# A change to a kernel

A Trainium2 kernel in Tile. Each change is traced through the code before it is run; then its result is given, and at the end why.

## The inputs

From the reference program:

~~~python
D_MODEL = 1024
BATCH = 1
SEQ = 2048
DEPTH = 1
CHUNK = 64
N_META = 16
D_MIX = D_MODEL
HEAD_DIM = 64
LRU_WIDTH = D_MIX // 4
LRU_HEADS = LRU_WIDTH // HEAD_DIM
CONV_A = 4
LRU_C = 8.0
FOX_WIDTH = D_MIX // 2
FOX_HEADS = FOX_WIDTH // HEAD_DIM
Q_BLOCK = 128
RWKV_WIDTH = D_MIX - LRU_WIDTH - FOX_WIDTH
RWKV_HEADS = RWKV_WIDTH // HEAD_DIM
W_RANK = 64
A_RANK = 64
G_RANK = 128
V_RANK = 32
GN_EPS = 64e-5
A_COLS = 2 * LRU_WIDTH
B_COLS = 3 * FOX_WIDTH + FOX_HEADS
C_COLS = 3 * RWKV_WIDTH + W_RANK + A_RANK + G_RANK
D_IN = A_COLS + B_COLS + C_COLS
C_SPLITS = (RWKV_WIDTH, 2 * RWKV_WIDTH, 3 * RWKV_WIDTH, 3 * RWKV_WIDTH + W_RANK, 3 * RWKV_WIDTH + W_RANK + A_RANK)
D_FF = 2816
CONV_F = 3
EPS = 1e-6
kernel_name = "hybrid_lru_fox_rwkv7_stream_block"
~~~

The reference program's inputs, by name, type and shape:

~~~text
x: float32 [1, 2048, 1024]
meta_tokens: float32 [16, 1024]
norm_mix_pre: float32 [1, 1024]
norm_mix_post: float32 [1, 1024]
norm_ffn_pre: float32 [1, 1024]
norm_ffn_post: float32 [1, 1024]
w_in: float32 [1, 1024, 3080]
w_out: float32 [1, 1024, 1024]
lru_conv_w: float32 [1, 4, 256]
lru_conv_b: float32 [1, 256]
lru_gate_a_w: float32 [1, 4, 64, 64]
lru_gate_a_b: float32 [1, 256]
lru_gate_x_w: float32 [1, 4, 64, 64]
lru_gate_x_b: float32 [1, 256]
lru_lambda: float32 [1, 256]
fox_f_bias: float32 [1, 8]
rwkv_mu: float32 [1, 1024]
rwkv_w0: float32 [1, 256]
rwkv_w_up: float32 [1, 64, 256]
rwkv_a0: float32 [1, 256]
rwkv_a_up: float32 [1, 64, 256]
rwkv_g_up: float32 [1, 128, 256]
rwkv_v0: float32 [0, 256]
rwkv_v_down: float32 [0, 256, 32]
rwkv_v_up: float32 [0, 32, 256]
rwkv_k_k: float32 [1, 256]
rwkv_k_a: float32 [1, 256]
rwkv_r_k: float32 [1, 4, 64]
rwkv_ln_w: float32 [1, 256]
rwkv_ln_b: float32 [1, 256]
ffn_up: float32 [1, 1024, 5632]
ffn_conv: float32 [1, 3, 5632]
ffn_down: float32 [1, 2816, 1024]
~~~

## The kernel

This version passes the check below. Parts that the changes do not touch are left out, as marked.

~~~python
from contextlib import ExitStack, nullcontext
import concourse.bass as bass
import concourse.tile as tile
from concourse import mybir
from concourse.masks import make_identity
from concourse._compat import with_exitstack
F32 = mybir.dt.float32
F32R = mybir.dt.float32r
BF16 = mybir.dt.bfloat16
I32 = mybir.dt.int32
AF = mybir.ActivationFunctionType
ALU = mybir.AluOpType
# ... lines 13 to 15 left out
P = 128
D = 1024
KD = D // P
META = 16
SEQ = 2048
# ... lines 21 to 26 left out
NFF = FF // P
class Core:
    def __init__(self, tc, ctx):
        self.tc = tc
        self.nc = tc.nc
        self.ctx = ctx
        self.uid = 0
        nc = self.nc
        self.const = ctx.enter_context(tc.tile_pool(name="const", bufs=1))
        self.ident = self.const.tile([P, P], F32, name="ident")
# ... lines 37 to 43 stand in the diff
        return f"{s}_{self.uid}"
    def evac(self, out, src):
        self.flip ^= 1
        if self.flip:
            self.acted = self.nc.scalar.activation(out, src, AF.Copy)
        else:
            self.nc.vector.tensor_copy(out, src)
    def row_bcast(self, vec, name):
        n = vec.shape[0]
        t = self.const.tile([P, n], F32, name=name)
        self.nc.sync.dma_start(t[:], vec.rearrange("(o n) -> o n", o=1).broadcast_to([P, n]))
        return t
RSQRT_SEED = float(0x5F3759DF)
def rsqrt(nc, y, x, t, each=None):
    stt = nc.vector.scalar_tensor_tensor
    nc.vector.tensor_scalar(y.bitcast(I32), x.bitcast(I32), -0.5, RSQRT_SEED, op0=ALU.mult, op1=ALU.add)
    for i in range(3):
        stt(t, y, -0.5, y, op0=ALU.mult, op1=ALU.mult)
        nc.vector.tensor_tensor(t, t, x, op=ALU.mult)
        if each is not None and i == 2:
# ... lines 64 to 88 left out
def rstd_of(core, v, src, width, junk):
    ss = v[:, 4:5]
    if core.root:
        half = width // 2
        sums = ss, v[:, 5:6]
        for i, acc in enumerate(sums):
            cs = slice(half * i, half * i + half)
            core.nc.scalar.activation(junk[:, cs], src[:, cs], AF.Square, accum_out=acc)
        return rstd_root(core, v, sums, width)
    core.nc.scalar.activation(junk, src, AF.Square, accum_out=ss)
    if core.power is not None:
        ms, y = v[:, 0:1], v[:, 2:3]
        core.nc.vector.tensor_scalar(ms, ss, 1.0 / width, EPS, op0=ALU.mult, op1=ALU.add)
# ... lines 102 to 111 stand in the diff
        rs = rstd_of(core, v[:rows], xt[:rows], D, junk[:rows])
    nc.vector.scalar_tensor_tensor(xt[:rows], xt[:rows], rs, gain[:rows], op0=ALU.mult, op1=ALU.mult)
    transpose_split(core, psum, xt, rows, pieces)
def transpose_split(core, psum, xt, rows, pieces):
    nc = core.nc
    for k0 in range(0, KD, 4):
        ps = psum.tile([P, 4, P], F32, tag="mm", name=core.n("pst"))
        for k in range(4):
            nc.tensor.transpose(
                ps[:, k, :rows], xt[:rows, (k0 + k) * P : (k0 + k + 1) * P], core.ident[:rows, :rows]
            )
# ... lines 123 to 130 stand in the diff
    load_parts(core, raws, src, hi[:], lo[:])
    return hi, lo
def load_parts(core, raws, src, hi, lo, behind=()):
    pool, tag, bufs = raws
    raw = pool.tile(list(hi.shape), F32, tag=tag, name=core.n("raw"), bufs=bufs)
    core.loaded = core.nc.sync.dma_start(raw[:], src)
    with ExitStack() as order:
        for ins in behind:
            order.enter_context(core.tc.issue_after(ins.ins))
        core.rounded = core.nc.scalar.activation(hi, raw[:], AF.Copy)
    core.nc.vector.tensor_tensor(lo, raw[:], hi, op=ALU.subtract)
# ... lines 142 to 145 left out
def w_in_tokens(part):
    tiles = [(0, META)] + [(META + P * i, P) for i in range(SEQ // P)]
    cuts = ((0, 4, 7), (7, 10, 13), (13, 15, 17))[part]
    return [tiles[a:e] for a, e in zip(cuts, cuts[1:])]
def w_in_norm(core, pools, psum, x, meta, gain, part):
    blocks = []
    for b, tl in enumerate(w_in_tokens(part)):
        t0 = tl[0][0]
        n = sum(r for _, r in tl)
        hi = pools["xn"].tile([P, KD, n], F32R, tag=f"xh{b}", name=core.n("xh"))
        lo = pools["xn"].tile([P, KD, n], F32R, tag=f"xl{b}", name=core.n("xl"))
        blocks.append((t0, n, tl, hi, lo))
    def tile(block, s, rows):
        t0, _, _, hi, lo = block
        src = meta if s < META else x[s - META : s - META + rows, :]
        late = part == 1 and (s, rows) not in blocks[0][2][:2]
        after = (lambda: core.tc.issue_after(core.rounded.ins)) if late else nullcontext
        norm_transpose(core, pools, psum, src, rows, gain, [(hi, lo, s - t0, 0, rows)], after)
    core.unturned = []
    for block in blocks:
        for s, rows in block[2]:
            if part == 0 and block is blocks[1]:
                core.unturned.append((block, s, rows))
            else:
                tile(block, s, rows)
    core.turn_tile = lambda: tile(*core.unturned.pop(0))
# ... lines 172 to 184 stand in the diff
        core.turns += part == 2
        pl, tags = (pools["nt"], ("nt_x", "nt_x")) if core.turns % 4 > 1 else (pools["w"], ("wh", "wl"))
        pair = [pl.tile([P, KD, P], F32R, tag=tag, name=core.n(s)) for s, tag in zip(("wh", "wl"), tags)]
    for t, kept in zip(pair, w_in_kept(scr, c0)):
        t = t[:].rearrange("p k c -> p (k c)").bitcast(F32)
        core.loaded = core.nc.sync.dma_start(*((kept, t) if part == 0 else (t, kept)))
    return pair
def w_in_step(core, pools, psum, weights, block, kind, c0, scr):
    nc = core.nc
    wh, wl = weights
    st = pools["st"]
    t0, n, tl, hi, lo = block
    ps = psum.tile([P, 512], F32, tag="mm", name=core.n("psp"))
    for k in range(KD):
        mm3(nc, ps[:, :n], wh[:, k], wl[:, k], hi[:, k], lo[:, k], k == 0, k == KD - 1)
    if kind in ("q", "k"):
        sc = 0.125 if kind == "q" else 1.0
        r0 = c0 - (512 if kind == "q" else 1024)
        oh = st.tile([P, 400], F32R, tag="sth", name=core.n("sth"))
        ol = st.tile([P, 400], F32R, tag="stl", name=core.n("stl"))
        core.acted = nc.scalar.activation(oh[:, :n], ps[:, :n], AF.Copy, scale=sc)
        nc.vector.scalar_tensor_tensor(ol[:, :n], ps[:, :n], sc, oh[:, :n], op0=ALU.mult, op1=ALU.subtract)
        nc.sync.dma_start(scr[kind + "h"][r0 : r0 + P, t0 : t0 + n], oh[:, :n].bitcast(F32))
        nc.sync.dma_start(scr[kind + "l"][r0 : r0 + P, t0 : t0 + n], ol[:, :n].bitcast(F32))
# ... lines 209 to 211 left out
    if kind != "v":
        r0 = c0 if kind == "a" else c0 - 2056 + A_ROWS
# ... lines 214 to 218 left out
        for i, (s, rows) in enumerate(tl):
# ... lines 220 to 234 left out
def w_in_gate(core, pools, psum, w_in, blocks, scr, part):
    nc = core.nc
    c0 = 2048
    home, tag = ("w", "wh") if part else ("us", "us")
    w = pools[home].tile([P, KD, P], F32R, tag=tag, name=core.n("fw"))
    flat, kept = w[:].rearrange("p k c -> p (k c)").bitcast(F32), w_in_kept(scr, 3 * D)[0]
    if part == 0:
        raw = pools["st"].tile([P, KD, 8], F32, tag="stv", name=core.n("fraw"))
        nc.sync.dma_start(raw[:], w_in[:, c0 : c0 + 8].rearrange("(k p) c -> p k c", p=P))
        nc.vector.memset(w[:].bitcast(F32), 0.0)
        nc.scalar.activation(w[:, :, 0:8], raw[:], AF.Copy)
        nc.vector.tensor_tensor(w[:, :, 32:40], raw[:], w[:, :, 0:8], op=ALU.subtract)
# ... lines 247 to 249 left out
    def products(t0, n, tl, hi, lo):
        ps = psum.tile([P, 512], F32, tag="mm", name=core.n("psf"))
        for k in range(KD):
            nc.tensor.matmul(ps[:, :n], w[:, k], hi[:, k], start=k == 0, stop=False)
            nc.tensor.matmul(ps[:, :n], w[:, k], lo[:, k], start=False, stop=k == KD - 1)
        a = pools["st"].tile([8, 400], F32, tag="sth", name=core.n("fa"))
        nc.scalar.activation(a[:, :n], ps[32:40, :n], AF.Copy)
# ... lines 257 to 260 left out
def w_in_part(core, pools, psum, w_in, blocks, scr, part):
    gate = w_in_gate(core, pools, psum, w_in, blocks, scr, part)
    units = [("c", 2056 + P * i) for i in range(8)] + [("a", P * i) for i in range(4)]
    units += [(s, c + P * i) for s, c in (("k", 1024), ("v", 1536), ("q", 512)) for i in range(4)]
    waiting = [None]
    def step(*args):
        after = w_in_step(core, pools, psum, *args, scr)
        if waiting[0]:
            waiting[0]()
        waiting[0] = after
# ... lines 271 to 277 stand in the diff
            gate(*block)
            yield i > 0
            for w, kind, c0 in firsts:
                step(w, block, kind, c0)
                if i == 0:
                    core.turn_tile()
                yield i > 0
            while core.unturned:
                core.turn_tile()
        del units[:2]
# ... lines 288 to 292 left out
    for kind, c0 in units[:-2]:
        w = w_in_weights(core, pools, w_in, c0, scr, part)
        for block in blocks:
            step(w, block, kind, c0)
            yield block is blocks[-1]
    last = [(w_in_weights(core, pools, w_in, c0, scr, part), kind, c0) for kind, c0 in units[-2:]]
    for block in blocks:
        for w, kind, c0 in last:
            step(w, block, kind, c0)
            yield kind == "q" and c0 == last[-1][2]
def scratch(tc, ctx, core):
    dr = ctx.enter_context(tc.tile_pool(name="scr", bufs=1, space=DRAM))
    scr = {
# ... lines 306 to 312 left out
        "mix": dr.tile([D, T], F32, name="scr_mix"),
        "h": dr.tile([T, D], F32, name="scr_h"),
        "ff": dr.tile([FF, SEQ], F32, name="scr_ff"),
        "part": dr.tile([SEQ, D], F32, name="scr_part"),
        "us": dr.tile([NFF, P, 4 * 512], F32, name="scr_us"),
        "wo": dr.tile([KD, 2, P, D], F32, name="scr_wo"),
        "wk": dr.tile([3 * D // P + 1, 2, P, D], F32, name="scr_wk"),
# ... lines 320 to 322 left out
        scr[s] = dr.tile([512, T], F32, name="scr_" + s)
# ... lines 324 to 332 left out
    core.future = c.tile([META, META], F32, name="future")
    core.futureb, core.identb = (c.tile([P, P], BF16, name=s) for s in ("futureb", "identb"))
# ... lines 335 to 340 left out
    core.ones_row = c.tile([1, P], F32, name="ones_row")
    nc.vector.memset(core.ones_row[:], 1.0)
    core.ccol = c.tile([P, NKT, NH], F32, name="ccol")
    nc.vector.memset(core.ccol[:], 0.0)
    core.cref = c.tile([P, NKT, NH], F32, name="cref")
    core.ncref = c.tile([1, NKT, NH], F32, name="ncref")
    core.ctail = c.tile([NH, META], F32, name="ctail")
    nc.vector.memset(core.ctail[:], 0.0)
    core.ones_col = c.tile([P, 1], F32R, name="ones_col")
    nc.vector.memset(core.ones_col[:].bitcast(F32), 1.0)
    core.ones_64 = c.tile([META, 64], F32, name="ones_64")
    nc.vector.memset(core.ones_64[:], 1.0)
    core.ones_8 = c.tile([NH, 1], F32, name="ones_8")
    nc.vector.memset(core.ones_8[:], 1.0)
def gate_block(core, R, f_bias, scr, tl):
    nc = core.nc
    t0, n = tl[0][0], sum(r for _, r in tl)
    if t0 == 0:
        core.fb = core.const.tile([NH, 1], F32, name="fb")
        nc.sync.dma_start(core.fb[:], f_bias.rearrange("(h o) -> h o", o=1))
# ... lines 361 to 367 stand in the diff
    nc.scalar.activation(a, a, AF.Ln, bias=1.0)
    nc.vector.tensor_scalar(x, x, core.fb[:], 0.0, op0=ALU.add, op1=ALU.min)
    nc.vector.tensor_tensor(x, x, a, op=ALU.subtract)
    o = META if t0 else 0
    call = R.t([NH, 512], "sq")[:, : o + n]
    c = call[:, o:]
    if o:
        nc.vector.tensor_copy(call[:, :o], core.ctail[:])
    nc.vector.tensor_tensor_scan(
# ... lines 377 to 380 left out
    nc.scalar.activation(ch, c, AF.Copy, scale=-1.0)
    nc.vector.scalar_tensor_tensor(cl, c, -1.0, ch, op0=ALU.mult, op1=ALU.subtract)
# ... lines 383 to 385 left out
    ps = R.pe()
# ... lines 387 to 391 left out
        ps = R.pe()
# ... lines 393 to 395 left out
    ps = R.pe()
# ... lines 397 to 401 left out
    nc.scalar.activation(core.ncref[:, js].rearrange("p j h -> p (j h)"), ps[0:1, :w], AF.Copy, scale=-1.0)
class Attn:
    ONES = 1
    def __init__(self, core, pool, psum, more, scr):
        self.core, self.pool, self.psum, self.more, self.scr = core, pool, psum, more, scr
# ... lines 407 to 431 left out
    def fixed(self, q, k, ones):
        if q is not None:
# ... lines 434 to 436 left out
        if k is not None:
# ... lines 438 to 457 left out
    def keys(self, h, nt):
        nc, scr = self.nc, self.scr
        n = META + P * (nt - 1)
# ... lines 461 to 477 left out
        def values():
            nc.sync.dma_start(v1[:, : nt - 1], scr["v"][: n - META, r].rearrange("(j p) d -> p j d", p=P))
            nc.sync.dma_start(v1[:META, nt - 1], scr["v"][n - META : n, r])
# ... lines 481 to 483 left out
        nc, core, scr = self.nc, self.core, self.scr
        k1, k2, v1 = keys
        r = slice(64 * h, 64 * h + 64)
        t0, n, ref = META + 512 * b, 512, 4 * b
# ... lines 488 to 499 left out
        for i, (qo, rows, prior) in enumerate(qt):
# ... lines 501 to 518 left out
        ps = self.mx()
# ... lines 520 to 532 left out
    def meta(self, pool):
        nc, core, scr = self.nc, self.core, self.scr
# ... lines 535 to 542 left out
        for t, r0, src in ((k2, 0, "kh"), (q3, 0, "qh"), (k1, 0, "kh"), (k1, 64, "kl"), (q1, 0, "qh"), (q1, 64, "qh"), (q2, 0, "ql")):
            nc.sync.dma_start(t[r0 : r0 + 64].bitcast(F32), heads(src))
# ... lines 545 to 550 left out
        ps = eight(self.mx(), META)
# ... lines 552 to 561 left out
        nc.vector.scalar_tensor_tensor(sh[:, 0], sh[:, 0], -1.0, ref, op0=ALU.mult, op1=ALU.subtract)
        tt(sh[:, 1], ref, col, op=ALU.subtract)
        yield
        ps = self.mx()
# ... lines 566 to 568 left out
        ps = eight(self.mx(), META)
# ... lines 570 to 594 left out
    def weights(self, h, b, keys, queries, fill):
        nc, core, scr = self.nc, self.core, self.scr
        k1, k2, v1 = keys
        q1, q2, bias = queries
        t0, n = META + 512 * b, 512
# ... lines 600 to 607 left out
        def group_scores(group):
            nonlocal done
            out = []
            for jj in range(0, len(group), 2):
# ... lines 612 to 615 left out
                for j, rows, c0, mw, mo in group[jj : jj + 2]:
                    w, ks = n - c0, P * j
                    ps = self.ps("sc", 2)
                    nc.tensor.matmul(ps[:rows, :w], k1[:, ks : ks + rows], q1[:, c0:n], start=True, stop=False)
                    self.scored = nc.tensor.matmul(
                        ps[:rows, :w], k2[:, ks : ks + rows], q2[:, c0:n], start=False, stop=True
# ... lines 622 to 631 left out
        def group_values(group, ps_, start, end):
# ... lines 633 to 636 left out
            for i, ((p, _), (j, rows, c0, mw, mo)) in enumerate(zip(ps_, group)):
                at = 64 * (i % 2)
                with core.tc.issue_after(self.scored.ins):
# ... lines 640 to 644 left out
                if i % 2 == 0 and i + 1 < len(group):
                    core.tc.add_manual_dep(
                        mm.ins, ps_[i + 1][1].ins.name,
# ... lines 648 to 663 left out
        def ending(po, acc):
            while len(self.later) > 8:
                self.later.pop(0)[2]()
            o, oh = self.t([64, 512], "o", bufs=4), self.t([64, 512], "oh")
            c1 = kt[1][2]
            nc.scalar.activation(oh[:, c1:n], po[64:128, c1:n], AF.Copy)
            if c1:
                nc.scalar.activation(o[:, :c1], po[0:64, :c1], AF.Copy)
# ... lines 672 to 677 left out
            def single():
                ps = self.mx()
                nc.tensor.matmul(ps[0:1, :n], core.ones_col[:].bitcast(F32), acc[:, :n], start=True, stop=True)
                core.acted = nc.scalar.activation(acc[0:1, :n], ps[0:1, :n], AF.Copy)
                queue.dma_start(scr["den"][h : h + 1, ts], acc[0:1, :n])
                queue.dma_start(dcol[:, :g], scr["den"][h, ts].rearrange("(p c) -> p c", c=g))
            def total():
                ah, al = (self.t([P, 512], "oh", F32R) for _ in range(2))
                core.acted = nc.scalar.activation(ah[:, :n], acc[:, :n], AF.Copy)
                nc.gpsimd.tensor_tensor(al[:, :n], acc[:, :n], ah[:, :n], op=ALU.subtract)
# ... lines 688 to 690 left out
                nc.scalar.activation(acc[0:1, :n], ps[0:1, :n], AF.Copy)
                queue.dma_start(scr["den"][h : h + 1, ts], acc[0:1, :n])
                queue.dma_start(dcol[:, :g], scr["den"][h, ts].rearrange("(p c) -> p c", c=g))
            def invert():
# ... lines 695 to 697 left out
                queue.dma_start(rb[0][:, :n], scr["rden"][h : h + 1, ts].broadcast_to([64, n]))
# ... lines 699 to 702 left out
            for d, f in zip(self.DELAYS, (single if queue is nc.gpsimd else total, invert, scale)):
# ... lines 704 to 716 left out
    def flush(self):
# ... lines 718 to 720 left out
        while self.loads:
            self.loads.pop(0)()
# ... lines 723 to 727 left out
    def tick(self):
        self.clock += 1
        while self.later and self.later[0][0] <= self.clock:
            with self.core.tc.issue_after(self.reduced.ins):
                self.later.pop(0)[2]()
        if self.clock % 2:
            with self.core.tc.issue_after(self.reduced.ins):
                next(self.beside, None)
    AHEAD = 2
    def run(self, pool, third):
        self.queue = self.nc.sync
        ready = []
        for half, bs in enumerate(((0, 1), (2, 3))):
            if half:
                self.rear(third, "k2_2")
                self.beside = self.meta(pool)
            for h in range(NH):
                self.wide = (half, h) >= WIDE
                keys = self.keys(h, 4 * bs[-1] + 5)
                for b in bs:
# ... lines 748 to 751 left out
                    if len(ready) == self.AHEAD:
                        self.weights(*ready.pop(0), fill)
# ... lines 754 to 768 left out
        while len(self.later) > 1:
            self.later.pop(0)[2]()
def columns(core, pool, psum, vecs, name, out=None):
    nc = core.nc
    total = sum(v.shape[0] for v in vecs)
    if out is None:
        out = core.const.tile([P, total], F32, name=name)
    at = 0
    rows = pool.tile([P, P], F32, tag="colrows", name=core.n("rows"))
    todo = list(vecs)
    done = 0
    while todo:
        v = todo.pop(0)
# ... lines 782 to 869 left out
class Rwkv:
# ... lines 871 to 876 left out
        self.core, self.pool, self.dpool, self.psum, self.epsum = core, pool, dpool, psum, epsum
        self.scr, self.k = scr, k
# ... lines 879 to 887 left out
        raw = self.t([P, 2, 260], "raw", bufs=2)[:, :, : c1 - c0]
# ... lines 889 to 892 left out
        raw = self.raw(C0R + row, c0 - 1, c0 + n)
# ... lines 894 to 902 left out
        c0 = PAD + self.start(b)
        nc, k, core = self.nc, self.k, self.core
# ... lines 905 to 921 left out
        for rows, s, out in ((slice(0, 64), "w0_h", sig), (slice(64, 128), "a0_h", av)):
# ... lines 923 to 932 left out
        rows = min(P, n)
        spans = [(q, p) for q in range(n // rows) for p in range(2)]
        ps = self.pe()
# ... lines 936 to 951 left out
        ps = both(self.pe())
# ... lines 953 to 982 left out
        ps = self.pe()[:, : 2 * n]
# ... lines 984 to 987 left out
    def chunks(self, b, nch, sg, rav, bk, wc, bon):
        nc, k, core = self.nc, self.k, self.core
# ... lines 990 to 995 left out
        for c0 in range(0, m2, 4):
# ... lines 997 to 1061 left out
        xt, xr, u1, x1 = (xu[:, i] for i in range(4))
# ... lines 1063 to 1084 left out
        ps = bank(32)
# ... lines 1086 to 1088 left out
        tt(u1, ps, m1.to_broadcast([P, m2, 32]), op=ALU.mult)
        yield
        ps = bank(32)
# ... lines 1092 to 1096 left out
        ps = bank(32)
# ... lines 1098 to 1104 left out
        ps = bank(32)
# ... lines 1106 to 1111 left out
        ps = bank(32)
# ... lines 1113 to 1118 left out
        ps = bank(64)
# ... lines 1120 to 1160 left out
        gain = self.ps().rearrange("p (c a t) -> p c a t", a=2, t=64)
# ... lines 1162 to 1188 left out
        mean, ss, r1, t0 = (sm[:R_, i] for i in range(4))
# ... lines 1190 to 1239 left out
        t0 = self.start(b) + a
# ... lines 1241 to 1286 left out
    t0 = max(0, Rwkv.start(b))
    n = min(T, Rwkv.start(b + 1)) - t0
    c0 = PAD + t0
# ... lines 1290 to 1304 left out
        ps = R.pe()
# ... lines 1306 to 1336 left out
        self.core, self.pools, self.wide, self.turn = core, pools, False, -1
# ... lines 1338 to 1345 left out
def w_out_split(core, pool, w_out, scr):
    for k in range(KD):
        raw = pool.tile([P, D], F32, tag="nt_x", name=core.n("raw"))
        with core.tc.issue_after(core.loaded.ins):
            core.nc.sync.dma_start(raw[:], w_out[k * P : (k + 1) * P, :])
        yield
        hi, lo = (pool.tile([P, D], F32R, tag="nt_x", name=core.n("wo")) for _ in range(2))
        with core.tc.issue_after(core.acted.ins):
            core.nc.scalar.activation(hi[:], raw[:], AF.Copy)
        core.nc.vector.tensor_tensor(lo[:], raw[:], hi[:], op=ALU.subtract)
        with core.tc.issue_after(core.loaded.ins):
            for i, t in enumerate((hi, lo)):
                core.nc.sync.dma_start(scr["wo"][k, i], t[:].bitcast(F32))
        yield
def w_out_load(core, pool, scr):
    nc = core.nc
    wh = pool.tile([P, KD, D], F32R, tag="woh", name="woh", bufs=1)
    wl = pool.tile([P, KD, D], F32R, tag="wol", name="wol", bufs=1)
# ... lines 1364 to 1367 left out
def w_out_tile(core, pool, psum, scr, w, x, meta, gain, s, rows, v, after=(), behind=()):
# ... lines 1369 to 1373 left out
    with ExitStack() as order:
        for ins in after:
            order.enter_context(core.tc.issue_after(ins.ins))
        load_parts(core, (pool, "wr", 1), mixed, mh[:, :, :rows], ml[:, :, :rows], behind)
    xt = pool.tile([P, D], F32, tag="wx", name=core.n("wx"))
    nc.sync.dma_start(xt[:rows], meta[s : s + rows, :] if s < META else x[s - META : s - META + rows, :])
    halves = []
    for c in range(2):
        ps = psum.next()
# ... lines 1383 to 1386 left out
    junk = pool.tile([P, D], BF16, tag="jk", name=core.n("jk"), bufs=1)
    add_normed(core, pool, halves, rows, gain, xt, [junk[:, 512 * c : 512 * c + 512] for c in range(2)])
    nc.sync.dma_start(scr["h"][s : s + rows, :], xt[:rows])
    return rstd_of(core, v[:rows], xt[:rows], D, junk[:rows]) if v is not None else None
def add_normed(core, pool, halves, rows, gain, x, junk):
# ... lines 1392 to 1396 left out
    if core.root:
        r1 = rstd_root(core, v[:rows], (s0, s1), D)
    else:
        nc.vector.tensor_tensor(s0, s0, s1, op=ALU.add)
        r1 = rstd_from(nc, v[:rows], s0, D, core.apart)
    for c in range(2):
        cs = slice(512 * c, 512 * c + 512)
        y = halves[c][:rows]
        nc.vector.scalar_tensor_tensor(y, y, r1, gain[:rows, cs], op0=ALU.mult, op1=ALU.mult)
        core.finished = nc.vector.tensor_tensor(x[:rows, cs], x[:rows, cs], y, op=ALU.add)
def add_scaled(core, pool, halves, gain, x, junk):
# ... lines 1408 to 1412 left out
    for c, y in enumerate(halves):
        nc.vector.tensor_tensor(y, y, gain[:, 512 * c : 512 * c + 512], op=ALU.mult)
    r1 = rstd_root(core, v, sums, D)
# ... lines 1416 to 1423 left out
HK = KD // 2
# ... lines 1425 to 1430 left out
def ffn_fetch(core, pool, scr, s, rows):
    xt = pool.tile([P, D], F32, tag="nt_x", name=core.n("xt"))
    t0 = s + META - HALO
    core.nc.sync.dma_start(xt[:rows], scr["h"][t0 : t0 + rows, :])
    return xt
def ffn_norm(core, psum, xt, s, rows, rs, gain, quarters, sup, after=nullcontext):
    nc = core.nc
    with after():
        nc.vector.scalar_tensor_tensor(xt[:rows], xt[:rows], rs[:rows], gain[:rows], op0=ALU.mult, op1=ALU.mult)
    for half in range(2):
        ps = psum.tile([P, 4, P], F32, tag="mm", name=core.n("pst"))
        for k in range(HK):
            k0 = P * (HK * half + k)
            nc.tensor.transpose(ps[:, k, :rows], xt[:rows, k0 : k0 + P], core.ident[:rows, :rows])
# ... lines 1445 to 1458 left out
def ffn_sums(core, q, after=nullcontext):
    q["t3"] = q["b0"]
    for k in range(HK):
        for o, x, y in (("t1", "b0", "a0"), ("t2", "b1", "t1"), ("t3", "b1", "b0"), ("t4", "a1", "t2")):
            with after():
                core.nc.gpsimd.tensor_tensor(q[o][:, k], q[x][:, k], q[y][:, k], op=ALU.subtract)
            yield
def split(core, hi, lo, src, eng=None):
    core.nc.scalar.activation(hi, src, AF.Copy)
    (eng or core.nc.vector).tensor_tensor(lo, src, hi, op=ALU.subtract)
def ffn_operand(core, pools, q, i):
    core.slot = (getattr(core, "slot", -1) + 1) % len(pools)
# ... lines 1471 to 1474 left out
def up_sums(core, pool, w_up, scr, js):
# ... lines 1476 to 1478 left out
    for j, z in ((j, n * i) for j in js for i in range(2)):
# ... lines 1480 to 1485 left out
        for o, x, y in ((v0, g0, v0), (g0, v1, g0), (g1, g1, g0)):
            tt(o, x, y, op=ALU.subtract)
# ... lines 1488 to 1490 left out
def down_sums(core, raws, w_down, scr, after):
    nc = core.nc
    for k in range(DOWN_PAIRS):
        l0, r0, l1, r1 = q = [raws.tile([P, 512], F32, tag="uq", name=core.n("ds")) for _ in range(4)]
# ... lines 1495 to 1497 left out
        for i, (o, x, y) in enumerate(((l0, r0, l0), (r0, r1, r0), (r1, r1, l0), (l1, l1, r1))):
            with after():
                nc.gpsimd.tensor_tensor(o[:], x[:], y[:], op=ALU.subtract)
# ... lines 1501 to 1503 left out
SUM_OF = {"s1": ("v0", "v1", ALU.add), "s2": ("s1", "g0", ALU.subtract), "s4": ("g1", "s2", ALU.subtract),
          "s3": ("g0", "v0", ALU.subtract)}
class UpWeights:
    def __init__(self, core, raws, ring, w_up, scr, j, sup):
        self.core, self.raws, self.ring, self.w_up, self.scr, self.j = core, raws, ring, w_up, scr, j
        self.own = sup == 0 and j not in EARLY
        self.raw = {s: self.load(s) for s in ("g0", "v0", "v1", "g1")} if self.own else {}
    def new(self):
        return self.raws.tile([P, HK, P], F32, tag="uq", name=self.core.n("uq"))
    def load(self, s):
        raw, j = self.new(), self.j
        if s in SUMS:
            src = self.kept(s)
        else:
            r0, c0 = 512 * int(s[1]), FF * (s[0] == "v") + P * j
            src = self.w_up[r0 : r0 + 512, c0 : c0 + P].rearrange("(k p) c -> p k c", p=P)
        self.core.nc.sync.dma_start(raw[:], src)
# ... lines 1521 to 1524 left out
    def operand(self, i):
        core, s = self.core, OPERANDS[i][0]
# ... lines 1527 to 1535 left out
        self.ring.append(self.ring.pop(0))
# ... lines 1537 to 1552 left out
def ffn_up(core, raws, ring, pool, banks, w_up, cw, scr, between, tokens):
# ... lines 1554 to 1557 left out
    ahead = UpWeights(core, raws, ring, w_up, scr, 0, 0)
# ... lines 1559 to 1563 left out
    def conv(src, u, j, n):
        y = pool.tile([P, FBLK], F32, tag="uy", name=core.n("uy"), bufs=UY)
        cc = u * NFF + j
        core.taken = nc.scalar.activation(y[:, :n], src[:, 2 : n + 2], AF.Copy, scale=cw[:, 88 + cc : 89 + cc])
        for i in (1, 0):
            core.conved = stt(
                y[:, :n], src[:, i : n + i], cw[:, 44 * i + cc : 44 * i + cc + 1], y[:, :n], op0=ALU.mult, op1=ALU.add
# ... lines 1571 to 1575 left out
        core.pooled = nc.gpsimd.tensor_tensor(v[:, :n], g[:, :n], v[:, :n], op=ALU.mult)
        nc.sync.dma_start(scr["ff"][P * j : P * j + P, b0 : b0 + n], v[:, :n])
    for at, (sup, j) in enumerate(units):
# ... lines 1579 to 1583 left out
        if more:
            ahead = UpWeights(core, raws, ring, w_up, scr, *units[at + 1][::-1])
        ws_next, bank = [], {}
        turn ^= 1
        for i, (name, (_, _, at_)) in enumerate(PRODUCTS.items()):
# ... lines 1589 to 1595 left out
            behind = nullcontext()
            if name in ("p1", "p5", "p6"):
                t = s({"p1": "ga", "p5": "vb", "p6": "u2"}[name])
                copied = nc.scalar.activation(t, ps, AF.Copy)
                ga, vb, u2 = (t, None, None) if name == "p1" else (ga, t, None) if name == "p5" else (ga, vb, t)
                if at == 0:
                    behind = core.tc.issue_after(copied.ins)
            with behind:
# ... lines 1604 to 1625 left out
            else:
                src = ps
                if not more:
                    src = s("ga")
                    nc.scalar.activation(src, ps, AF.Copy)
                va = conv(src, 1, j, n[0])
# ... lines 1632 to 1642 left out
def down_operands(core, raw, slot, w_down, scr, k, some=range(len(DOWN_PRODUCTS))):
    out, of = [], list(DOWN_PRODUCTS.values())
    for i in some:
        s, t = of[i][1], raw()
        if s in DOWN_SUMS:
            a = 512 * DOWN_SUMS.index(s)
            src = scr["ds"][k, :, a : a + 512]
        else:
            r0, c0 = P * (2 * k + int(s[1])), 512 * (s[0] == "r")
            src = w_down[r0 : r0 + P, c0 : c0 + 512]
        core.nc.sync.dma_start(t, src)
# ... lines 1654 to 1657 left out
class Down:
    def __init__(self, core, spool, fpool, rpool, epool, psum, scr, gain, out):
        self.core, self.spool, self.fpool, self.rpool, self.epool, self.psum = core, spool, fpool, rpool, epool, psum
        self.scr, self.gain, self.out = scr, gain, out
    def side(self, k, pair):
        core, nc = self.core, self.core.nc
        u = self.fpool.tile([P, 8, P], F32, tag="u", name=core.n("u"))
        src = self.scr["ff"][2 * P * k : 2 * P * (k + 1), 2 * P * pair : 2 * P * (pair + 1)]
        self.loaded = nc.sync.dma_start(
            u[:, 0:4].rearrange("p (j i) t -> p j (i t)", j=2), src.rearrange("(j p) t -> p j t", p=P)
# ... lines 1668 to 1675 left out
        tt(s2, s1, a0, op=ALU.subtract)
        tt(s3, a0, b0, op=ALU.subtract)
        tt(s4, a1, s2, op=ALU.subtract)
# ... lines 1679 to 1683 left out
    def pair(self, pair, ks, weights, ahead, rest=None, stored=False, following=None):
        core, nc = self.core, self.core.nc
        tt = nc.vector.tensor_tensor
        ps = {s: self.bank() for s in DOWN_PRODUCTS}
        if rest:
            ps["rb"] = self.bank()
        def products(k, side, some):
            for (name, (s, _)), wk in list(zip(DOWN_PRODUCTS.items(), weights(k)))[some]:
                last = k == ks[-1] and not (rest and name in ("p2", "p3", "p4"))
                mm3(nc, ps[name][:], *side[s], wk[:, 0], wk[:, 1], k == ks[0], last, stored)
        kept = []
        for i, k in enumerate(ks):
# ... lines 1696 to 1700 left out
            while kept and not (rest and following is None and k == ks[-2]):
                products(*kept.pop(0))
            if stored and i == DOWN_STORED:
                for name, half in zip(("p4", "rb", "p2", "p3"), self.parts):
                    if name == "rb":
                        nc.scalar.activation(ps[name][:], half[:], AF.Copy)
                    else:
                        tt(ps[name][:], ps[name][:], half[:], op=ALU.add)
            if following is not None and k == ks[-DOWN_FETCH]:
                with core.tc.issue_after(self.loaded.ins):
# ... lines 1711 to 1721 left out
        nc.scalar.activation(la, ps["p1"][:], AF.Copy)
        nc.scalar.activation(rb, ps["p5"][:], AF.Copy)
        nc.scalar.activation(lb, ps["p7"][:], AF.Copy)
# ... lines 1725 to 1733 left out
    def fetch(self, pair):
        out = []
        for i, c in ((0, 0), (0, 512), (1, 0), (1, 512)):
            t0 = P * (2 * pair + i)
            t = self.rpool.tile([P, 512], F32, tag="dq", name=self.core.n("pt"))
            self.core.nc.sync.dma_start(t[:], self.scr["part"][t0 : t0 + P, c : c + 512])
            out.append(t)
        return out
    def rows(self, pair):
        out = []
        for i in range(2):
            t0 = META + P * (2 * pair + i)
            t = self.spool.tile([P, D], F32, tag="hx", name=self.core.n("hx"))
# ... lines 1747 to 1749 left out
    def first(self, pair, ks, weights, ahead):
        nc = self.core.nc
        for i, halves in zip((1, 0), self.pair(pair, ks, weights, ahead)):
            t0 = P * (2 * pair + i)
            for c, y in enumerate(halves):
                nc.sync.dma_start(self.scr["part"][t0 : t0 + P, 512 * c : 512 * c + 512], y)
    def second(self, pair, ks, weights, ahead, rest, stored, following):
        core, nc = self.core, self.core.nc
        a, b, junk = self.pair(pair, ks, weights, ahead, rest, stored, following)
        with core.tc.issue_after(self.loaded.ins):
            hx = self.rows(pair)
        for i, halves in ((0, b), (1, a)):
            t0 = P * (2 * pair + i)
            for c, done in enumerate(add_scaled(core, self.spool, halves, self.gain, hx[i], junk)):
                if following is None:
                    nc.sync.dma_start(self.out[t0 : t0 + P, 512 * c : 512 * c + 512], done)
            if following is not None:
# ... lines 1767 to 1773 left out
class Beside:
# ... lines 1775 to 1778 left out
    def step(self):
        while self.gens:
# ... lines 1781 to 1783 left out
            except StopIteration:
                self.gens.pop(0)
# ... lines 1786 to 1795 left out
def recurrences(core, R, lk, f_bias, scr, blocks, part):
# ... lines 1797 to 1799 left out
    for b in ((0, 1, 2), (3, 4, 5), (6, 7, 8))[part]:
# ... lines 1801 to 1806 left out
_INS = [
    "x", "meta_tokens", "norm_mix_pre", "norm_mix_post", "norm_ffn_pre", "norm_ffn_post", "w_in", "w_out",
# ... lines 1809 to 1812 left out
_OUTS = [((1, SEQ, D), "float32")]
@with_exitstack
def hybrid_block_kernel(ctx: ExitStack, tc: tile.TileContext, args, out):
    a = {s: v[0] if s != "meta_tokens" else v for s, v in args.items()}
    nc = tc.nc
    core = Core(tc, ctx)
    scr = scratch(tc, ctx, core)
    x, meta = a["x"], a["meta_tokens"]
# ... lines 1821 to 1825 left out
    def pool(es, name, bufs, **kw):
        return es.enter_context(tc.tile_pool(name=name, bufs=bufs, **kw))
    right = {"side": "right"}
    early = {"reuse_waits": "tile"}
    def spread(pl, vec, name):
        t = pl.tile([P, D], F32, tag=name, name=name)
        nc.sync.dma_start(t[:], vec.rearrange("(o n) -> o n", o=1).broadcast_to([P, D]))
        return t
    rsv = base.tile([P, 6 * len(FFN_TILES)], F32, name="rsv")
    cw = base.tile([P, 3 * 2 * NFF], F32, name="ffn_cols")
    with ExitStack() as p1:
        core.const = pool(p1, "const1", 1)
        dp = pool(p1, "dp", 2, space=DRAM)
        rec = ExitStack()
        ps_rw = pool(rec, "ps_rw", 2, space=PSUM, **right)
        ps_ae = pool(rec, "ps_ae", 1, space=PSUM, **right)
        rc = pool(rec, "rc", 1, **right)
        gp = pool(rec, "gp", 1, **right)
# ... lines 1844 to 1856 stand in the diff
                units = w_in_part(core, pools, ps_mm, a["w_in"], blocks, scr, part)
                for i in range(READY if part == 0 else 0):
# ... lines 1859 to 1865 stand in the diff
                    for r in range(0, A_ROWS + C_ROWS, P):
                        with tc.issue_after(core.powered.ins):
                            nc.gpsimd.dma_start(scr["p"][r : r + P, 0:PAD], zeros[:])
                    with tc.issue_after(core.powered.ins):
# ... lines 1870 to 1876 stand in the diff
                        {
                            s[5:]: (v.rearrange("h d -> (h d)") if s == "rwkv_r_k" else v)
                            for s, v in a.items() if s.startswith("rwkv_")
                        },
                    )
                    lk = lru_consts(
                        core, gp, ps_ae,
                        {
                            "conv_w": a["lru_conv_w"], "conv_b": a["lru_conv_b"], "ga_w": a["lru_gate_a_w"],
# ... lines 1886 to 1891 left out
                    p1c.close()
                    R = Rwkv(core, rp, dp, ps_rw, ps_ae, scr, rk)
                    beside = Beside(PACE)
                i = READY + 1 if part == 0 else 1
                for whole in units:
                    if whole and i == READY + 1:
                        beside.add(recurrences(core, R, lk, a["fox_f_bias"], scr, blocks, part))
# ... lines 1899 to 1901 left out
                    if part == 1 and i > 1:
                        next(split_out, None)
                    if part and i % 2 == 0:
                        with tc.issue_after(core.loaded.ins):
                            next(sums, None)
                    i += 1
                run(sums) if part == 2 else None
                if part < 2:
                    following = w_in_norm(core, pools, ps_mm, x, meta, g_pre, part + 1)
                else:
                    core.power = None
# ... lines 1913 to 1926 left out
    with ExitStack() as p3:
# ... lines 1928 to 1931 left out
        g_fpre = spread(gf, a["norm_ffn_pre"], "g_fpre")
# ... lines 1933 to 1939 left out
        with p2:
            ps_wo.append(pool(p2, "ps_wo2", 1, space=PSUM, **right))
            banks = Banks(core, [(ps_f[0], "up", 3), (ps_wo[0], "wo", 2), (ps_wo[1], "wo", 1)])
            g_post = spread(pool(p2, "gpost", 1, **right), a["norm_mix_post"], "g_post")
# ... lines 1944 to 1948 left out
            for i, (f, rows) in enumerate(FFN_TILES):
                with tc.issue_after(at.steps[-2].ins) if i in HELD else nullcontext():
                    rs[i] = w_out_tile(
                        core, wp, banks, scr, w, x, meta, g_post, f + META - HALO, rows,
# ... lines 1953 to 1958 left out
                if i == LATE:
                    with tc.issue_after(core.finished.ins):
                        at.later.pop()[2]()
                for _ in range(NORMS if i > LATE else 0):
                    if todo:
                        q, f, rows = todo.pop(0)
                        xt = ffn_fetch(core, np_, scr, f, rows)
                        ffn_norm(core, ps_n, xt, f, rows, rs[q], g_fpre, quarters[0], 0)
# ... lines 1967 to 1973 left out
        def fetch():
            if todo:
                q, f, rows = todo.pop(0)
                fetched.append((q, f, rows, ffn_fetch(core, np_, scr, f, rows)))
        def slot():
            down.append(down.pop(0))
            home = down[-1]
            return home.tile([P, 2, 512], F32R, tag="dw", name=core.n("dw")) if hasattr(home, "tile") else home
        def between(sup, j):
# ... lines 1983 to 1999 left out
            elif fetched:
                q, f, rows, xt = fetched.pop(0)
                fetch()
                behind = lambda: tc.issue_after(core.conved.ins)
                if rs[q] is None:
# ... lines 2005 to 2007 left out
                    for half, acc in enumerate(sums_):
                        with tc.issue_after(core.taken.ins):
                            nc.scalar.activation(
                                junk[:rows], xt[:rows, 512 * half : 512 * half + 512], AF.Square, accum_out=acc
                            )
                    with behind():
                        rs[q] = rstd_root(core, v, sums_, D)
                ffn_norm(core, ps_n, xt, f, rows, rs[q], g_fpre, quarters[sup], sup, behind)
                if not fetched:
                    sums.append(ffn_sums(core, quarters[sup], lambda: tc.issue_after(core.pooled.ins)))
# ... lines 2018 to 2020 left out
        later = down_sums(core, tmp, a["ffn_down"], scr, lambda: tc.issue_after(core.pooled.ins))
# ... lines 2022 to 2025 left out
    with ExitStack() as p4:
# ... lines 2027 to 2030 left out
        g_fpost = dpe.tile([P, D], F32, tag="gain", name="g_fpost")
# ... lines 2032 to 2039 left out
        ended = core.taken.ins, core.conved.ins
        def weights(k):
            have = ws.setdefault(k, [])
            if len(have) < len(DOWN_PRODUCTS):
                raw = lambda: dwr.tile([P, 512], F32, tag="dq", name=core.n("raw"))[:]
                with ExitStack() as behind:
                    for ins in ended if k in range(*DOWN_HELD) else ():
                        behind.enter_context(tc.issue_after(ins))
# ... lines 2048 to 2051 left out
        for i in range(2):
            rest.append(dwn.tile([P, 2, D], F32R, tag=f"r{i}", name=core.n("dwn")))
        for pair in range(pairs - 1):
            def ahead(i):
                if pair == DOWN_REST and i == DOWN_AHEAD:
                    for i, t in enumerate(rest):
                        at = P * (2 * DOWN_PAIRS + i)
                        with tc.issue_after(steps.loaded.ins):
                            load_parts(core, (dpo, "hx", None), a["ffn_down"][at : at + P, :], t[:, 0], t[:, 1])
            steps.first(pair, range(DOWN_CUT), weights, ahead)
            if pair == 1:
                gain = a["norm_ffn_post"].rearrange("(o n) -> o n", o=1).broadcast_to([P, D])
                nc.sync.dma_start(g_fpost[:], gain)
        def ahead(i):
            k = DOWN_CUT + i - DOWN_AHEAD
            if k in range(DOWN_CUT, DOWN_PAIRS):
                with tc.issue_after(steps.loaded.ins):
# ... lines 2069 to 2073 left out
def kernel(**inputs):
# ... lines 2075 to 2081 left out
    for name in _INS:
        a = _np.ascontiguousarray(inputs[name])
        arrays[f"in_{name}_dram"] = a
        args[name] = nc.dram_tensor(
            f"in_{name}_dram", a.shape, _mybir.dt.from_np(a.dtype), kind="ExternalInput"
        ).ap()
    shape, dtype = _OUTS[0]
    out = nc.dram_tensor("out_0_dram", shape, _mybir.dt.from_np(_np.dtype(dtype)), kind="ExternalOutput").ap()
# ... lines 2090 to 2093 left out
~~~

## The check

Each version is built for the chip and then run in the instruction-level simulator with its race detector on. The run must end, and the outputs must be finite and agree with the reference within bounds. A version can fail by a data race, a semaphore race, a deadlock, NaN or inf, wrong values, a read of memory that it has not written, or a refusal by the build. The simulator fills memory that was never written with NaN and refuses most reads of bytes that still belong to an earlier tile. Tile gives a tile its slot at its first write; tiles of one tag take their slots in the order in which the code first writes them, while other ready work may be reordered; a deadlock over slots is found when the kernel is built.

## Change 1, to the kernel above

~~~diff
--- before.py
+++ after.py
@@ -37,7 +37,7 @@
         make_identity(nc, self.ident[:])
         self.flip = 0
         self.root = self.apart = False
-        self.power = None
+        self.power, self.held = None, []
         self.turns = 0
     def n(self, s):
         self.uid += 1
@@ -102,10 +102,13 @@
         core.powered = core.nc.gpsimd.tensor_tensor(y, ms, core.power[: ms.shape[0], :], op=ALU.pow)
         return y
     return rstd_from(core.nc, v, ss, width, core.apart)
+def token_load(core, pools, src, rows):
+    xt = pools["nt"].tile([P, D], F32, tag="nt_x", name=core.n("xt"))
+    core.nc.sync.dma_start(xt[:rows], src)
+    return xt
 def norm_transpose(core, pools, psum, src, rows, gain, pieces, after=nullcontext):
     nc = core.nc
-    xt = pools["nt"].tile([P, D], F32, tag="nt_x", name=core.n("xt"))
-    nc.sync.dma_start(xt[:rows], src)
+    xt = core.held.pop(0) if core.held else token_load(core, pools, src, rows)
     junk = pools["st"].tile([P, D], BF16, tag="stv", name=core.n("xj"))
     v = pools["nt"].tile([P, 6], F32, tag="rs", name=core.n("rs"))
     with after():
@@ -123,8 +126,8 @@
         ks = slice(k0, k0 + 4)
         for hi, lo, c, r0, n in pieces:
             ds_, ss_ = slice(c, c + n), slice(r0, r0 + n)
-            nc.scalar.activation(hi[:, ks, ds_], ps[:, :, ss_], AF.Copy)
-            nc.vector.tensor_tensor(lo[:, ks, ds_], ps[:, :, ss_], hi[:, ks, ds_], op=ALU.subtract)
+            core.high = nc.scalar.activation(hi[:, ks, ds_], ps[:, :, ss_], AF.Copy)
+            core.low = nc.vector.tensor_tensor(lo[:, ks, ds_], ps[:, :, ss_], hi[:, ks, ds_], op=ALU.subtract)
 def split_load(core, pool, raws, src, shape, tag):
     hi = pool.tile(shape, F32R, tag=tag + "h", name=core.n(tag + "h"))
     lo = pool.tile(shape, F32R, tag=tag + "l", name=core.n(tag + "l"))
@@ -172,13 +175,15 @@
     return blocks
 def w_in_kept(scr, c0):
     return scr["wk"][c0 // P]
-def w_in_weights(core, pools, w_in, c0, scr, part, raw=None):
+def w_in_weights(core, pools, w_in, c0, scr, part, raw=None, behind=False):
     src = w_in[:, c0 : c0 + P].rearrange("(k p) c -> p k c", p=P)
     if raw is not None:
         pair = hi, lo = [pools["w"].tile([P, KD, P], F32R, tag=s, name=core.n(s)) for s in ("wh", "wl")]
         core.loaded = core.nc.sync.dma_start(raw, src)
-        core.rounded = core.nc.scalar.activation(hi[:], raw, AF.Copy)
-        core.nc.vector.tensor_tensor(lo[:], raw, hi[:], op=ALU.subtract)
+        with core.tc.issue_after(core.high.ins) if behind else nullcontext():
+            core.rounded = core.nc.scalar.activation(hi[:], raw, AF.Copy)
+        with core.tc.issue_after(core.low.ins) if behind else nullcontext():
+            core.nc.vector.tensor_tensor(lo[:], raw, hi[:], op=ALU.subtract)
     elif part == 0:
         pair = split_load(core, pools["w"], (pools["nt"], "nt_x", None), src, [P, KD, P], "w")
     else:
@@ -271,7 +276,7 @@
     if part == 0:
         raws = pools["rp"].tile([P, 2, KD, P], F32, tag="rw_e", name=core.n("raw"))
         firsts = [
-            (w_in_weights(core, pools, w_in, c0, scr, part, raws[:, i]), kind, c0)
+            (w_in_weights(core, pools, w_in, c0, scr, part, raws[:, i], i > 0), kind, c0)
             for i, (kind, c0) in enumerate(units[:2])
         ]
         for i, block in enumerate(blocks):
@@ -361,7 +366,8 @@
     def new(s, dt=F32):
         return R.t([NH, 400], s, dt)[:, :n]
     x = new("k")
-    nc.sync.dma_start(x, scr["f"][:, t0 : t0 + n])
+    with core.tc.issue_after(core.begun):
+        nc.sync.dma_start(x, scr["f"][:, t0 : t0 + n])
     a = new("r")
     nc.scalar.activation(a, x, AF.Abs, bias=core.fb[:])
     nc.scalar.activation(a, a, AF.Exp, scale=-1.0)
@@ -1844,13 +1850,15 @@
         rp = pool(rec, "rp", 1, **right)
         with ExitStack() as p1a:
             ps_mm = pool(p1a, "ps_mm", 5, space=PSUM)
-            g_pre = spread(pool(p1a, "gpre", 1), a["norm_mix_pre"], "g_pre")
+            gpre = pool(p1a, "gpre", 1)
             pools = {"xn": pool(p1a, "xn", 1), "nt": pool(p1a, "nt", 4), "w": pool(p1a, "w", 2), "st": pool(p1a, "st", 2)}
             pools["us"], pools["rp"] = pool(p1a, "us", 1), rp
             sums = up_sums(core, pools["us"], a["ffn_up"], scr, EARLY)
             split_out = w_out_split(core, pools["nt"], a["w_out"], scr)
             core.power = core.const.tile([P, 1], F32, name="power")
             nc.vector.memset(core.power[:], -0.5)
+            core.held = [token_load(core, pools, meta, META), token_load(core, pools, x[:P, :], P)]
+            g_pre = spread(gpre, a["norm_mix_pre"], "g_pre")
             following = w_in_norm(core, pools, ps_mm, x, meta, g_pre, 0)
             for part in range(3):
                 blocks = following
@@ -1859,7 +1867,7 @@
                     while not next(units):
                         pass
                     if i == 4:
-                        begun = core.loaded.ins
+                        core.begun = core.loaded.ins
                 if part == 0:
                     zeros = pools["st"].tile([P, PAD], F32, tag="sth", name="zeros")
                     nc.vector.memset(zeros[:], 0.0)
@@ -1870,7 +1878,7 @@
                         attn_consts(core)
                     shared, core.const = core.const, rc
                     p1c = ExitStack()
-                    p1c.enter_context(tc.issue_after(begun))
+                    p1c.enter_context(tc.issue_after(core.begun))
                     p1c.enter_context(tc.issue_after(core.powered.ins))
                     rk = rwkv_consts(
                         core, gp, ps_ae,
~~~

### Trace

1. Inventory of the diff.
- `Core.__init__` adds `self.held = []`.
- `token_load` takes over the `nt_x` tile and its sync DMA. `norm_transpose` pops `core.held` when it is non-empty.
- `transpose_split` names its ScalarE write `core.high` and its VectorE write `core.low`.
- `w_in_weights` gains `behind`, which puts the ScalarE rounding after `core.high` and the VectorE subtraction after `core.low`. These touch tags `wh`/`wl` and the raw half in `rw_e`.
- `w_in_part` passes `i > 0` as `behind`.
- `gate_block` puts the DMA of `scr["f"]` after `core.begun`.
- The kernel opens `gpre`, loads two held tiles, then fills `g_pre`. `begun` becomes `core.begun`.

2. Do the held tiles reach the right token rows? For part 0, `w_in_tokens` gives cuts (0, 4, 7). Block 0 is therefore (0,16), (16,128), (144,128), (272,128), and block 1 is (400,128), (528,128), (656,128). `w_in_norm` runs `for block in blocks: for s, rows in block[2]`, and only block 1 goes to `core.unturned`. The first call has s=0 and rows=16, with source `meta`; it pops `token_load(core, pools, meta, META)`. The second has s=16 and source `x[0:128]`; it pops the load of `x[:P, :]`. The third finds the list empty and loads `x[128:256]` itself. Order, rows and sources agree.

3. Are any unwritten rows of a held tile read? Held tile 0 has partitions 0 to 15 written. `norm_transpose` uses `xt[:rows]` in the norm, and the transpose reads `xt[:rows, ...]` with `ident[:rows, :rows]`, rows=16. Held tile 1 has all 128 written. Nothing beyond the DMA's rows is touched in the printed lines. The destination `xt[:rows]` is [16, 1024] against `meta` [16, 1024]. `meta` carries no batch index, because the argument dictionary exempts `meta_tokens`.

4. Could something pop a held tile other than these two calls? `sums = up_sums(...)` and `split_out = w_out_split(...)` are generators, and their first `next` comes in later parts. `w_out_split` takes `nt_x` tiles directly and never looks at `held`. The list is empty after two pops, so parts 1 and 2 always go through `token_load`.

5. Slots of `nt_x`: the pool `nt` has 4 buffers. First writes now run held0, held1, tile 2, tile 3, which is the order in which the four tiles were written before. A fifth tile waits for held0's release after its transposes. Those transposes need `g_pre`, whose DMA needs no slot of `nt`. It is traced after both held DMAs on the same sync queue and waits on neither. No cycle arises.

6. `g_pre` is now allocated after pools `xn`, `nt`, `w`, `st` and `us` are open, while its own pool was opened first. Is that legal? `core.power = core.const.tile(...)` in the same block likewise takes a tile from an older open pool after newer ones were opened. `gpre` still holds one [128, 1024] F32 tile in one buffer. No byte total changes in this hunk, nor in any other, since no tile is added. The gain is written whole by a broadcast DMA before `scalar_tensor_tensor` reads `gain[:rows]`, and Tile tracks that dependence by access.

7. `core.high` and `core.low`: are they set when read? `following = w_in_norm(..., 0)` is run before `w_in_part`, a generator whose body starts at the first `next`. By then four tiles times two `k0` groups have run `transpose_split`. `core.high` is the ScalarE write of tile (272,128), k0=4, and `core.low` is the VectorE subtraction after it. `activation` and `tensor_tensor` results carry `.ins`, as `core.acted.ins` and `core.finished.ins` show elsewhere.

8. Do the new edges match engines and direction? For i=0 `behind` is False and both contexts are null. For i=1 the rounding is a ScalarE instruction queued behind a ScalarE instruction traced earlier. The subtraction is a VectorE one behind an earlier VectorE one. These edges carry no semaphore and only order the queue. The true dependence, `lo` reading `hi` and `raw`, is still tracked by Tile.

9. Can the i=1 edge close a loop over slots? `core.high` needs a `mm` PSUM tile, the last `xt` and block 0's `xh0`. The `mm` pool has 5 buffers, and up to this trace point block 0's transposes are its only printed users: eight tiles, each released by its own `high`/`low` pair. None of these waits for `wh` or `wl`. The two weight pairs take the two buffers of `wh` and `wl`, first written in code order: pair 0, then pair 1. The gate part 0 tile lives in `us`, not in `w`. The gate's `stv` raw tile follows the `xj` junk tiles, which end with their squares. The graph stays acyclic.

10. Does delaying the second rounding leave something reading it too early? `step(w, block, kind, c0)` runs matmuls on `wh[:, k]` and `wl[:, k]`, and Tile makes them wait on the writers. The raw half `raws[:, 1]` of `rw_e` is read by both instructions; a later use of that tag or memory waits on release after both. Later reads of `core.rounded` (`late` in part 1) receive an earlier ScalarE instruction, so those edges still point backwards.

11. `core.begun`: is it assigned before `gate_block` reads it? The assignment sits in `for i in range(READY if part == 0 else 0)` at i == 4, and the `p1c` block after that loop already reads the same value, so READY exceeds 4. `recurrences` is added at `i == READY + 1`, after that loop. Parts 1 and 2 reuse the attribute. Whether an omitted line still names the old local `begun` cannot be seen; both printed uses were renamed.

12. What does the edge do to the `scr["f"]` read? `core.loaded` is set from `nc.sync.dma_start` in the printed sites, and the gated read is on `nc.sync` as well. The block therefore adds one backward queue edge. Two DMAs on one queue are not ordered in completion, as the Trainium skill's DMA page says. The correctness of reading `scr["f"]` must therefore come from the dependence on the gate's writes. That is the same tracked DRAM tile and slice `[:, t0 : t0 + n]`, and a NoSync edge removes no wait. The begun DMA is a weight transfer and cannot depend on tile `k` of the recurrence, so no wait returns to it. `x` still goes to `new("k")`, and the DMA of `core.fb` stays outside the block.

13. Other neighbours: `memset(core.power)` still precedes every `pow`, in trace and by tracked access. No new operand is introduced for ScalarE, VectorE or GpSimd, and none of the moved instructions changes its memory. No GpSimd access to PSUM appears.

14. Weighing: the riskiest new access is the early load consumed blindly through `core.held.pop(0)`. It is closed by the part 0 order (0,16), (16,128) from `w_in_tokens` and by the deferral touching only `blocks[1]`. The next risk is a cycle from the queue edges, closed by each target being traced earlier and independent of the later slots. What remains is only the unseen lines. The forecast is that the version builds, runs to the end and agrees with the reference.

Verdict before the run: it passes the check (chance of passing: 93 in 100).

### Result

The version passed the check. It also gave the right result on a Trainium2 chip.

## Why change 1 passed

A near version read memory that it had not written, or went out of bounds:

~~~text
RuntimeError: Attempt to read data for sbuf tensor g_pre_112 (id: 9) accessed memory that's uninitialized
~~~

From that version to this one:

~~~diff
--- before.py
+++ after.py
@@ -38,5 +38,5 @@
         self.flip = 0
         self.root = self.apart = False
-        self.power = self.gain = None
+        self.power, self.held = None, []
         self.turns = 0
     def n(self, s):
@@ -103,11 +103,11 @@
         return y
     return rstd_from(core.nc, v, ss, width, core.apart)
+def token_load(core, pools, src, rows):
+    xt = pools["nt"].tile([P, D], F32, tag="nt_x", name=core.n("xt"))
+    core.nc.sync.dma_start(xt[:rows], src)
+    return xt
 def norm_transpose(core, pools, psum, src, rows, gain, pieces, after=nullcontext):
     nc = core.nc
-    xt = pools["nt"].tile([P, D], F32, tag="nt_x", name=core.n("xt"))
-    nc.sync.dma_start(xt[:rows], src)
-    if core.gain is not None and rows == P:
-        core.gain()
-        core.gain = None
+    xt = core.held.pop(0) if core.held else token_load(core, pools, src, rows)
     junk = pools["st"].tile([P, D], BF16, tag="stv", name=core.n("xj"))
     v = pools["nt"].tile([P, 6], F32, tag="rs", name=core.n("rs"))
@@ -1851,7 +1851,5 @@
         with ExitStack() as p1a:
             ps_mm = pool(p1a, "ps_mm", 5, space=PSUM)
-            g_pre = pool(p1a, "gpre", 1).tile([P, D], F32, tag="g_pre", name="g_pre")
-            gain = a["norm_mix_pre"].rearrange("(o n) -> o n", o=1).broadcast_to([P, D])
-            core.gain = lambda: nc.sync.dma_start(g_pre[:], gain)
+            gpre = pool(p1a, "gpre", 1)
             pools = {"xn": pool(p1a, "xn", 1), "nt": pool(p1a, "nt", 4), "w": pool(p1a, "w", 2), "st": pool(p1a, "st", 2)}
             pools["us"], pools["rp"] = pool(p1a, "us", 1), rp
@@ -1860,4 +1858,6 @@
             core.power = core.const.tile([P, 1], F32, name="power")
             nc.vector.memset(core.power[:], -0.5)
+            core.held = [token_load(core, pools, meta, META), token_load(core, pools, x[:P, :], P)]
+            g_pre = spread(gpre, a["norm_mix_pre"], "g_pre")
             following = w_in_norm(core, pools, ps_mm, x, meta, g_pre, 0)
             for part in range(3):
~~~

The easiest place to break was the order of the `g_pre` load against its first read. The part 0 walk begins with the `META` tile of 16 rows. Its `scalar_tensor_tensor` in `norm_transpose` reads `gain[:rows]` with rows = 16.

This version moves the two token loads ahead of the gain, but calls `spread(gpre, a["norm_mix_pre"], "g_pre")` before `w_in_norm(..., 0)`. All 128 partitions are therefore written earlier in the trace than any read, and Tile can make the read wait for the DMA.

The near version held that DMA in `core.gain` and called it only under `rows == P`. The first tile skipped it, so its multiply was traced before any write of `g_pre`. The message names `g_pre_112` and uninitialized memory. It does not name the reader, which is likely this multiply on the 16-row tile.

The deciding rule comes from the code and the message: the dependence that Tile draws for a read can only wait on a write traced earlier, and a VectorE read of SBUF memory never written is refused in the simulator.

The early token tiles are safe because `core.held` holds `meta` and `x[:P, :]`, the order in which block 0 asks for (0, 16) and (16, 128). The added `issue_after` edges point to instructions already traced.

The trace in hindsight. Step 6 decided it, with "written whole by a broadcast DMA before `scalar_tensor_tensor` reads `gain[:rows]`"; steps 2 to 4 close the pairing of held tiles with sources. Step 14 ranked `core.held.pop(0)` as riskiest, while the near run failed at the gain. Steps 9 and 11 leaned on left-out lines: other users of the `mm` pool, and any remaining use of the old local `begun`. The pass settles both for the simulated run, and the chip result was also right.

To carry over. When a constant's load is delayed behind data loads, run the loop's first trip by hand, including its odd-sized tile, and check that the load is traced before that trip's first read on every branch.
